# A change to a kernel

A Trainium2 kernel in raw Bass. Each change is traced through the code before it is run; then its result is given, and at the end why.

## The inputs

From the reference program:

~~~python
D_MODEL = 2048
BATCH = 1
SEQ = 256
DEPTH = 1
HEAD_DIM = 64
N_HEADS_SWA = 16
N_KV_SWA = 2
N_HEADS_FOX = 16
WINDOW = 128
BLOCK = 128
D_FF = 5632
CONV_WIDTH = 3
EPS = 1e-6
D_SWA = N_HEADS_SWA * HEAD_DIM
D_KV_SWA = N_KV_SWA * HEAD_DIM
D_FOX = N_HEADS_FOX * HEAD_DIM
D_MIX = D_SWA + D_FOX
D_IN = D_SWA + 2 * D_KV_SWA + 3 * D_FOX + N_HEADS_FOX
HEAD_DIM_2 = 128
DIL_PATTERNS = ((128, 1), (512, 4), (2048, 16))
A_HEADS_PER_GROUP = 4
A_HEADS = A_HEADS_PER_GROUP * len(DIL_PATTERNS)
A_OUT = A_HEADS_PER_GROUP * HEAD_DIM_2
B_HEADS = 8
B_WIDTH = B_HEADS * HEAD_DIM_2
MOBA_BLOCK = 256
MOBA_TOPK = 3
MOBA_CHUNK = 32
N_HEADS_TOTAL = A_HEADS + B_HEADS
N_BUCKETS = 32
MAX_DISTANCE = 2048
D_FF_2 = 4 * D_MODEL
SCALE = HEAD_DIM_2 ** -0.5
A_QKV = 3 * A_HEADS * HEAD_DIM_2
B_QKV = 3 * B_WIDTH
IN_WIDTH = A_QKV + B_QKV + 2 * D_MODEL
_drawn_inputs = setup_inputs
def setup_inputs(seed=0):
    out = dict(first_inputs(seed))
    for name, value in second_inputs(seed + 1).items():
        if name != "x":
            out[name + "_2"] = value
    return out
def setup_inputs(seed=0):
    import zlib
    import numpy as np
    out = dict(_drawn_inputs(seed))
    spreads = {}
    factors = {'conv_b': 3.313,
     'g_mix_2': 8.0,
     'q_norm_a_2': 8.0,
     'k_norm_a_2': 8.0,
     'q_norm_b_2': 8.0,
     'k_norm_b_2': 8.0,
     'g_mlp_2': 4.324}
    for name, (base, spread) in spreads.items():
        noise = np.random.default_rng([zlib.crc32(name.encode()), seed]).standard_normal(out[name].shape)
        drawn = base * np.exp(spread * noise) if base else spread * noise
        out[name] = __import__('jax').numpy.asarray(drawn.astype(out[name].dtype))
    for name, factor in factors.items():
        out[name] = (out[name] * factor).astype(out[name].dtype)
    return out
~~~

## The kernel

This version passes the check below. Parts that the changes do not touch are left out, as marked.

~~~python
from contextlib import ExitStack
import numpy as np
import concourse.bass as bass
from concourse import mybir
F32 = mybir.dt.float32
F32R = mybir.dt.float32r
ALU = mybir.AluOpType
ACT = mybir.ActivationFunctionType
AX = mybir.AxisListType
P = 128
T = 256
D = 2048
KT = D // P
EPS = 1e-6
# ... lines 15 to 17 left out
N_SWA = 16
N_KV = 2
N_FOX = 16
# ... lines 21 to 45 left out
HEADS_IT = 5
# ... lines 47 to 148 left out
        before = self.start[p - 1] // self.blocks + AHEAD if p else AHEAD - 1
        return range(before + 1, until + 1)
def make_stages():
# ... lines 152 to 157 left out
    for c, n in enumerate(CHUNKS1):
# ... lines 159 to 167 left out
class Chain:
    def __init__(self, eng, sem, per, index):
        self.eng, self.sem, self.per, self.base, self.n = eng, sem, per, index * per, 0
    def __call__(self, ins):
        ins.then_inc(self.sem, 1)
        self.n += 1
        self.eng.wait_ge(self.sem, self.base + self.n)
    def end(self):
        assert self.n == self.per, (self.n, self.per)
def build(nc, dram, out):
# ... lines 178 to 185 left out
    with ctx:
        def sb(name, shape, dt=F32):
            return ctx.enter_context(nc.sbuf_tensor(name, shape, dt))
        def sem(name):
            return ctx.enter_context(nc.semaphore(name))
# ... lines 191 to 211 left out
        ms = sb("ms", [P, 8])
        rs = sb("rs", [P, 8])
# ... lines 214 to 217 left out
        eps = sb("eps", [P, 1])
# ... lines 219 to 238 left out
        def in2_acc(g, h):
            return ((SB[2], SB[3]), G)[g % 2][h]
# ... lines 241 to 244 left out
        def token_banks(it):
            return (SB[2], SB[3]) if it % 2 == 0 else (SB[0], SB[4])
# ... lines 247 to 256 left out
        def mix_banks(p):
            return ((G[0], G[1]), (SB[2], SB[3]), (SB[0], SB[4]), (SB[1], MB))[p]
        def mix_steps(k):
            return [due for f in range(MIX_PARTS[2]) if mix_block(f)[0] == k for due in mix_due(f)]
        def gate(p, half):
            return heads[:, (2 * p + half) * 512:(2 * p + half + 1) * 512]
        def in2_scores(g):
            return SB[0] if g % 2 == 0 else SB[4]
        TURN_A = (0, 4, 1)
        def turn_bank(it, s):
            return SB[TURN_A[s]] if s < 3 else in2_scores(5 * it + s)
        upbf = upb[:, :, :].rearrange("p a t -> p (a t)")
        decay = [upbf[:, i * 384:(i + 1) * 384] for i in range(2)]
        def hb(i, n=T):
            return heads[:, i * T:i * T + n]
        q_swa, q_fox, k_fox, k_swa = (hb(i) for i in range(4))
        b_fox = hb(6)
        forget = hb(4, 2 * T)
        bias_swa = [hb(7), hb(8)]
        qk = [hb(2 * s, 2 * T) for s in range(5)]
        ub = [heads[:, i * 258:(i + 1) * 258] for i in range(4)]
        cv = [heads[:, 4 * 258 + i * T:4 * 258 + (i + 1) * T] for i in range(4)]
        yT = y[:, :, :].rearrange("p (h k) t -> p h (k t)", h=2)
        yflat = y[:, :, :].rearrange("p k t -> p (k t)")
        probs = [yflat[:, s * 384:(s + 1) * 384] for s in range(5)]
        probsT = [yflat[:, (5 + s) * 384:(6 + s) * 384] for s in range(5)]
        ident = cs[:, CS["ident"]:CS["ident"] + P]
        ones = cs[:, CS["ones"]:CS["ones"] + P]
        triu = cs[:, CS["triu"]:CS["triu"] + P]
        def cst(name, n=1):
            return cs[:, CS[name]:CS[name] + n]
        def par(name, k=0, n=1):
            o = PV[name]
            if isinstance(k, int):
                return pv[:, o + k:o + k + n]
            return pv[:, bass.ds(k + o, n)]
        G = [ctx.enter_context(nc.psum_tensor(f"G{i}", [P, 512], F32)) for i in range(2)]
        SB = [ctx.enter_context(nc.psum_tensor(f"SB{i}", [P, 512], F32)) for i in range(5)]
        MB = ctx.enter_context(nc.psum_tensor("MB", [P, 512], F32))
        landed = [sem(f"landed{i}") for i in range(RAW_SLOTS)]
        landed8 = [sem(f"landed_in2_{i}") for i in range(8)]
        hi_done, lo_done = sem("hi_done"), sem("lo_done")
        unit_used = sem("unit_used")
        mt_done = sem("mt_done")
        tmp_done = sem("tmp_done")
        summed = sem("summed")
        ev_done = sem("ev_done")
        gains_in, const_in, masks_in = sem("gains_in"), sem("const_in"), sem("masks_in")
        x_in = [sem(f"x_in{j}") for j in range(4)]
        bias_in = [sem(f"bias_in{i}") for i in range(5)]
        prep = sem("prep")
        rows_in_sb, rows_out, rows_ps = sem("rows_in_sb"), sem("rows_out"), sem("rows_ps")
        bias_used = sem("bias_used")
# ... lines 310 to 315 stand in the diff
        t_mm, t_copy, o_mm, o_sq, o_acc, og_done = (
            sem(f"att1_{n}") for n in ("turned", "copied", "outputs", "squares", "added", "gained"))
        pos_done, v_mm, v_copy = sem("pos_done"), sem("v_turned"), sem("v_copied")
        smax_c, pre_c = sem("maxima_step"), sem("sink_added")
        z_c, lf_mm, lf_copy, c_mm, c_done = (sem(f"forget_{n}") for n in ("step", "turned", "copied", "summed", "ready"))
        forget_out, forget_in = sem("forget_rows_out"), sem("forget_rows_in")
        maxima2, exps2, recips2, probs2, turned2, copied2, outputs2, join2 = (
            sem(f"att2_{n}") for n in ("maxima", "exps", "recips", "probs", "turned", "copied", "outputs", "join"))
        scores2 = sem("att2_scores")
        copied2_third = sem("att2_third_copied")
        hn_sq, hn_mm, hn_ms, hn_pow, hn_done, hn_k = (
            sem(f"head_norm_{n}") for n in ("sq", "turned", "ms", "pow", "done", "keys"))
        y_step, sqy, sqa, yg = sem("y_step"), sem("y_squared"), sem("squares_added"), sem("y_gained")
        u_scaled, conv_step, gelu_done, u_used, u_done = (
            sem(f"hidden_{n}") for n in ("scaled", "conv", "gelu", "product", "copied"))
        r_done = sem("relu_squared")
        sig_done, mix_c, mixed_done = sem("sigmoid_done"), sem("gated"), sem("mixed_done")
        mix_half, mix_turned = sem("mix_first_half"), sem("mix_turned")
        x_added, res_dve, x_done = (sem(f"x_{n}") for n in ("added", "residual", "done"))
        stored = sem("stored")
        back_mm, back_added = sem("turned_back"), sem("added_back")
        low_mm, low_step = sem("low_products"), sem("low_scaled")
        NORM_BEFORE = {"up1_0": (3,), "in2": (5,)}
        NORM_IN = {"pre": 0, "up1_0": 4, "in2": 6, "up2_0": 7}
        GAIN = {0: "pre_mix", 1: "pre_ffn", 2: "g_mix2", 4: "g_mlp2"}
        FILL = {"pre": 0, "up1_0": 1, "in2": 2, "out2": 3, "up2_0": 4}
        ACC_DONE = {0: (nfold, 5), 4: (nfold, 10), 6: (nfold, 15), 1: (o_acc, 15), 2: (o_acc, 16),
                    3: (sqa, KT - 1), 5: (sqa, 2 * (KT - 1)), 7: (sqa, 3 * (KT - 1))}
        FILL_IN = {3: (3, 1, 4), 5: (3, 1, 4)}
        ATTENTION_TILES = 16 + A_SLOTS + B_HEADS
        GROUP = {"A": (0, (0, 1, 2)), "3": (1, (3,)), "4": (2, (4,))}
        ST_NOW = [None, None, None, None]
        def tile_of(tensor, i):
            if isinstance(i, int):
                return tensor[:, i, :]
            return tensor[:, bass.ds(i, 1), :].rearrange("p a t -> p (a t)")
        def splits_when(st, it, p, last):
            if isinstance(it, int) and (st.name, it) in (("out2", 0), ("up1_0", 1)):
                return "after"
            if isinstance(it, int) and (st.name, it, p) == ("in1", 0, 2):
                return "after"
            if isinstance(it, int) and it == 0 and st.name == "out1":
                return "after"
            return "after" if is_wide(st, it) and p == WIDE[st.name] - 1 or st.name == "pre" and p else "before"
        APART = ("out1", f"dn1_{len(CHUNKS1) - 1}", "out2", f"dn2_{F2T // KT - 1}")
        def apart(st, p, last):
            return last and p == st.nm - 1 and st.name in APART
        def input_of(st, p):
            on_a = st.name == "out1" or st.name[:3] in ("dn1", "up2")
            return aS if on_a else hS
        def is_wide(st, it):
            return st.wide and isinstance(it, int) and it == 0
        def accumulator(st, it, p):
            if st.name == "pre" and p == 2:
                return SB[2]
            if is_wide(st, it) and st.name == "up1_0":
                return (G[st.bank(0)], G[st.bank(1)], SB[2], SB[3])[p]
            if is_wide(st, it):
                return (G[st.bank(0)], SB[2], SB[3], G[st.bank(1)])[p]
# ... lines 375 to 385 left out
        def scaled(eng, chain, a, b):
            tiles = slice(a, b)
            r = SB[1][:, 0:T].unsqueeze(1).to_broadcast([P, b - a, T])
            chain(eng.tensor_tensor(y[:, tiles, :], y[:, tiles, :], r, ALU.mult))
# ... lines 390 to 392 left out
        COPIED = {n: i + 1 for i, n in enumerate((0, 1, 2, 4, 6, 7))}
# ... lines 394 to 396 left out
        def product(eng, st, name, it):
# ... lines 398 to 405 left out
            eng.tensor_tensor(o, cv[p - 1], cv[p], ALU.mult).then_inc(u_used, 1)
# ... lines 407 to 454 left out
        for _c, _n in enumerate(CHUNKS1):
# ... lines 456 to 496 left out
        def _(sp):
# ... lines 498 to 546 left out
            for st in stages:
# ... lines 548 to 552 left out
                def one(it):
                    for k in range(1 if st.name == "pre" else 0, st.units):
                        if st.name == "in2":
                            turn, at = divmod(k, 3 * HEADS_IT)
                            if at == (5 if turn else 0):
                                if turn:
                                    sp.wait_ge(bias_used, 5 * (turn - 1) + 3)
                                load_bands(turn, range(3))
                            if at == 11:
                                if turn:
                                    sp.wait_ge(bias_used, 5 * turn)
                                load_bands(turn, range(3, 5))
# ... lines 565 to 585 left out
        for c, n in enumerate(CHUNKS1):
# ... lines 587 to 593 left out
        NORMS = [("x", D), (0, N_SWA * HD1), (1, N_FOX * HD1), (0, D), ("x", D), (0, D), ("x", D), (0, D)]
# ... lines 595 to 597 left out
        def _(pe):
            def mm(o, w, m, start, stop):
                return pe.matmul(o, w, m, start=start, stop=stop, skip_group_check=False)
            def idle_work(n):
                for _ in range(n):
                    mm(SB[3][:, 0:T], ident, cs[:, 0:T], True, True)
# ... lines 604 to 716 left out
            def turn_mixed(it, halves):
                for m in range(4):
                    for half in halves:
                        o = m % 2 * T + half * P
                        end = pe.transpose((SB[0], SB[4])[m // 2][:, o:o + P], gate(0, half)[:, m * P:(m + 1) * P], ident)
# ... lines 722 to 902 left out
            def norm_sums(n):
                src, _ = NORMS[n]
# ... lines 905 to 910 left out
                for c in range(2):
                    total = y[:, 0, c * P:(c + 1) * P] if src == "x" else acc[:, src, c * P:(c + 1) * P]
                    end = mm(SB[4 * c][:, 0:1], total, ones[:, 0:1], True, not split_sum)
                    if c == 0 and n in (3, 5):
                        end.then_inc(unit_used, 1)
                if split_sum:
# ... lines 917 to 919 left out
                    for c in range(2):
                        end = mm(SB[4 * c][:, 0:1], sq2[:, c * P:(c + 1) * P], ones[:, 0:1], False, True)
                end.then_inc(nsum, 1)
                if n in FILL_IN:
                    idle_work(FILL_IN[n][1])
            def norm_spread(n):
                pe.wait_ge(npow, n + 1)
# ... lines 927 to 930 left out
                for c in range(2):
                    end = mm(SB[1][:, c * P:(c + 1) * P], rs[:, c:c + 1].to_broadcast([P, P]), ident, True, True)
# ... lines 933 to 935 left out
            def scores(b, it):
# ... lines 937 to 941 left out
                for par_ in range(2):
                    at = slice(64 * par_, 64 * par_ + 64)
                    bank = SB[2 * b + par_]
# ... lines 945 to 947 left out
            def turn(bank, pr):
# ... lines 949 to 951 left out
            def step(name, it):
# ... lines 953 to 961 left out
                elif name == "P2":
                    pe.wait_ge(z_c, 6)
                    pe.wait_ge(rows_in_sb, 1)
                    for c in range(2):
                        end = pe.transpose(SB[4][:, c * P:(c + 1) * P], sq[:, T + c * P:T + (c + 1) * P], ident)
                    end.then_inc(lf_mm, 1)
                elif name == "P3":
                    pe.wait_ge(lf_copy, 1)
                    mm(SB[4][:, 0:P], og[:, 0, 0:P], triu, True, True)
                    mm(SB[4][:, P:T], og[:, 0, 0:P], ones, True, False)
                    mm(SB[4][:, P:T], og[:, 0, P:T], triu, False, True).then_inc(c_mm, 1)
                elif name in ("S0", "S1") and ST_NOW[0] == "in1":
                    scores(int(name[1]), it)
                elif name == "V":
# ... lines 976 to 978 left out
                    for c in range(2):
                        end = pe.transpose(SB[4][:, c * P:(c + 1) * P], vT[:, c * P:(c + 1) * P], ident)
                    end.then_inc(v_mm, 1)
                elif name in ("T0", "T1"):
                    b = int(name[1])
                    pe.wait_ge(s_norm, 2 * it + b + 1)
                    for s in (2 * b, 2 * b + 1):
                        end = turn(SB[s], probs[s])
# ... lines 987 to 1000 left out
                elif name[0] == "B":
# ... lines 1002 to 1014 left out
                    for c in range(4):
                        bank, at = (SB[1], in2_scores(h))[c // 2], c % 2 * P
# ... lines 1017 to 1026 left out
                elif name[0] == "T":
                    b, ss = GROUP[name[1]]
                    pe.wait_ge(probs2, 3 * it + b + 1)
                    for s in ss:
                        end = turn(turn_bank(it, s), probs[s])
# ... lines 1032 to 1044 left out
            for _ in range(9):
                mm(SB[3][:, 0:T], pv[:, 0:P], pv[:, 0:T], True, True)
            for st in stages:
# ... lines 1048 to 1050 left out
                if st.name == "in1":
                    pe.wait_ge(masks_in, 32)
                    mm(SB[4][0:A_HEADS + B_HEADS, 0:N_DIST], tab[0:N_BUCKETS + 4, 0:A_HEADS + B_HEADS],
# ... lines 1054 to 1062 left out
        def _(act):
# ... lines 1064 to 1112 left out
            def mtile(st, it, p, last):
# ... lines 1114 to 1125 left out
                if last and p == 0 and st.next and st.next.name in NORM_BEFORE:
                    act.activation(warm[:, :], eps[:, 0:1], ACT.Sqrt)
# ... lines 1128 to 1137 left out
                scale = HD1 ** -0.5 if st.name == "in1" and p < 2 else 1.0
                act.activation(tmp[:, st.bank(p), :], accumulator(st, it, p)[:, T:], ACT.Copy, scale=scale).then_inc(tmp_done, 1)
# ... lines 1140 to 1142 left out
                if st.name == "pre" and p == 2:
# ... lines 1144 to 1146 left out
                    act.activation(sq2[:, :], sq2[:, :], ACT.Ln, bias=1.0).then_inc(z_c, 1)
            def exps(slots, nms_):
                for s, m in zip(slots, nms_):
                    for n, cols in ((0, slice(0, P)), (1, slice(P, P + T))):
                        end = act.activation(probs[s][:, cols], probs[s][:, cols], ACT.Exp, bias=nm[:, m, n:n + 1],
                                             accum_out=den[:, s, n:n + 1])
                return end
            def scales(slots, nms_):
                for s, m in zip(slots, nms_):
                    for n, cols in ((0, slice(0, P)), (1, slice(P, P + T))):
                        end = act.activation(probs[s][:, cols], probs[s][:, cols], ACT.Copy, scale=rden[:, m, n:n + 1])
                return end
            def step(name, it):
                if name[:6] == "spread":
                    spread(int(name[6]))
                elif name[0] == "Y":
# ... lines 1163 to 1175 left out
                    if stage != "out2":
                        act.activation(tile_of(y, m), tile_of(y, m), ACT.Copy,
                                       scale=par("post_mix" if stage == "out1" else "post_ffn", m)).then_inc(yg, 1)
                elif name[0] == "H":
# ... lines 1180 to 1184 left out
                    act.activation(tile_of(aS, m)[:, 0:T], tile_of(x, m), ACT.Copy, scale=par("g_mlp2", m)).then_inc(h_hi, 1)
# ... lines 1186 to 1196 left out
                elif name == "V":
                    act.wait_ge(v_mm, it + 2)
                    act.activation(vN[:, 1, :, :].rearrange("p a b -> p (a b)"), SB[4][:, 0:T], ACT.Copy).then_inc(v_copy, 1)
                elif ST_NOW[1] == "in1" and name[0] == "S":
# ... lines 1201 to 1203 left out
                    if b == 0:
                        for j in range(2):
                            act.activation(esk[:, j, :], nm[:, j, :], ACT.Exp, bias=par("sinks", 8 * j + it))
# ... lines 1207 to 1218 left out
                    act.activation(sq2[:, :], MB[:, 0:T], ACT.Square).then_inc(o_sq, 1)
                elif name[0] == "G":
                    p = int(name[1])
                    c = int(ST_NOW[1][4])
                    i = 2 * sum(CHUNKS1[:c]) + it * 4 + p
                    act.wait_ge(conv_step, 3 * i + 3)
                    act.activation(cv[p], cv[p], ACT.Gelu_apprx_tanh).then_inc(gelu_done, 1)
                elif name == "Q":
                    act.wait_ge(mt_done, ST["in2"].g(0, it) + 1)
                    if it == 0:
                        act.wait_ge(npow, 7)
                    else:
                        act.wait_ge(hn_ms, it)
                    unread = [sq2[:, :], vT[:, :], acc[:, 1, :]]
                    for c, h, part in in2_parts(it):
                        if part == 2:
                            continue
                        square = unread.pop()
                        for half in range(2):
                            junk = square[:, half * P:(half + 1) * P]
                            at = in2_column(h, part, half)
                            end = act.activation(junk, in2_acc(it, half)[:, c * P:(c + 1) * P], ACT.Square,
                                                 scale=rs[:, half:half + 1], accum_out=ssq[:, at:at + 1])
                    end.then_inc(hn_sq, 1)
                    for c, h, part in in2_parts(it):
                        if part < 2:
                            continue
                        for half in range(2):
                            end = act.activation(vN[:, h % HEADS_IT, half, :], in2_acc(it, half)[:, c * P:(c + 1) * P], ACT.Copy,
                                                 scale=rs[:, half:half + 1])
                    end.then_inc(tmp_done, 1)
                elif name[0] == "B":
                    s = int(name[1])
                    act.wait_ge(hn_mm, 5 * it + s + 1)
                    act.activation(qk[s][:, T:], in2_scores(5 * it + s)[:, 0:T], ACT.Copy, scale=par("ka" if s < 3 else "kb")).then_inc(hn_k, 1)
                elif name in ("S2", "S3", "S4"):
                    b, ss = GROUP["A" if name == "S2" else name[1]]
                    act.wait_ge(maxima2, 3 * it + b + 1)
                    exps(ss, [ss[0]] * len(ss)).then_inc(exps2, 1)
                elif name[0] == "D":
                    b, ss = GROUP[name[1]]
                    act.wait_ge(recips2, 3 * it + b + 1)
                    scales(ss, [ss[0]] * len(ss)).then_inc(probs2, 1)
                elif name == "TA":
                    act.wait_ge(turned2, 3 * it + 1)
                    act.activation(probsT[2], turn_bank(it, 2)[:, 0:384], ACT.Copy).then_inc(copied2_third, 1)
                elif name[0] == "O":
                    b, ss = GROUP[name[1]]
                    act.wait_ge(outputs2, 3 * it + b + 1)
                    act.activation(tile_of(aS, it if b == 0 else A_SLOTS + 2 * it + b - 1)[:, 0:T], MB[:, 0:T],
                                   ACT.Copy).then_inc(a_hi, 1)
            def root(n):
# ... lines 1271 to 1277 stand in the diff
                act.wait_ge(nbc, n + 1)
                act.activation(rsb[:, src if n in (1, 2) else 0, :], SB[1][:, 0:T], ACT.Copy).then_inc(ncopy, 1)
            def fill_x(f, n):
                def leading(j):
                    for t in range(4 * j, 4 * j + 4):
                        wait_x(act, n, t)
                        act.activation(hS[:, t, 0:T], x[:, t, :], ACT.Copy, scale=par(GAIN[f], t)).then_inc(h_hi, 1)
                def squares(j):
                    act.activation(y[:, 4 * j:4 * j + 4, :], x[:, 4 * j:4 * j + 4, :], ACT.Square).then_inc(nsq, 1)
                if f == 0:
                    act.wait_ge(gains_in, 16)
                    for j in range(4):
                        if j >= 2:
                            split(stages[0], 0, 0, (j - 2,))
                        leading(j)
                    split(stages[0], 0, 1)
                    squares(0)
                    squares(1)
                    split(stages[0], 0, 2)
                    squares(2)
                    squares(3)
                else:
                    for j in range(4):
                        leading(j)
                        squares(j)
            def mix_stage(st):
                for it in range(st.iters):
                    last = it == st.iters - 1
                    for k in range(st.units):
                        if it == 0:
                            ST_NOW[1] = "in2"
                            for name, of in mix_steps(k):
                                step(name, of)
                            ST_NOW[1] = st.name
                        look_ahead(st, it, k)
                        if it and k == 1:
                            act.wait_ge(mix_turned, it)
                            for pair in range(2):
                                t = 4 * (it - 1) + 2 * pair
                                act.activation(y[:, t:t + 2, :], (SB[0], SB[4])[pair][:, :].rearrange("p (m t) -> p m t", m=2),
                                               ACT.Copy).then_inc(mixed_done, 2)
                        if k in (4, 8):
                            p = k // 4 - 1
                            act.wait_ge(mt_done, st.g(it, p) + 1)
                            for half in range(2):
                                end = act.activation(gate(p, half), mix_banks(p)[half][:, :], ACT.Sigmoid,
                                                     scale=rs[:, half:half + 1])
                            end.then_inc(sig_done, 1)
                        if last and k == 8:
                            act.wait_ge(mixed_done, MIX_KEPT)
                            for t in range(0, MIX_KEPT, 4):
                                act.activation(hS[:, t:t + 4, 0:T], y[:, t:t + 4, :], ACT.Copy).then_inc(h_hi, 4)
                act.wait_ge(mix_turned, st.iters)
                for pair in range(2):
                    t = MIX_KEPT + 2 * pair
                    act.activation(hS[:, t:t + 2, 0:T], (SB[0], SB[4])[pair][:, :].rearrange("p (m t) -> p m t", m=2),
                                   ACT.Copy).then_inc(h_hi, 2)
            act.wait_ge(half_set, 2)
            act.activation(warm[:, :], nhalf[:, 0:1], ACT.Copy)
            for st in stages:
# ... lines 1338 to 1344 left out
                if st.name == "in1":
                    act.wait_ge(rows_ps, 1)
                    act.activation(bias5[0:A_HEADS + B_HEADS, :, :].rearrange("h a b -> h (a b)")[:, 0:N_DIST],
                                   SB[4][0:A_HEADS + B_HEADS, 0:N_DIST], ACT.Copy).then_inc(rows_in_sb, 1)
# ... lines 1349 to 1356 left out
        def _(dve):
# ... lines 1358 to 1439 left out
            def read_apart(st, it, p):
# ... lines 1441 to 1443 left out
                if st.name == "out1":
                    m = it * 4 + p // 2
                    dve.tensor_tensor(low, low, rsb[:, 1, :], ALU.mult).then_inc(low_step, 1)
# ... lines 1447 to 1449 left out
                    dve.tensor_tensor(og[:, 1, :], high, rsb[:, 1, :], ALU.mult).then_inc(ev_done, 1)
# ... lines 1451 to 1475 left out
            def read_out(st, it, p):
# ... lines 1477 to 1482 left out
                def times_rms(dest):
# ... lines 1484 to 1486 left out
                    dve.tensor_tensor(dest, dest, rsb[:, 0, :], ALU.mult).then_inc(ev_done, 1)
# ... lines 1488 to 1493 left out
                if name == "pre":
                    if p < 2:
                        scaled_to((k_swa, vT[:, :])[p])
                    else:
# ... lines 1498 to 1503 left out
                        dve.scalar_tensor_tensor(sq2[:, :], z, -1.0, z, ALU.mult, ALU.min).then_inc(z_c, 1)
# ... lines 1505 to 1507 left out
                        dve.tensor_scalar(lf, lf, cst("sgn"), None, ALU.mult).then_inc(z_c, 1)
                elif name == "in1":
                    if p < 2:
                        dve.scalar_tensor_tensor((q_swa, q_fox)[p], A, HD1 ** -0.5, B, ALU.mult, ALU.add).then_inc(summed, 1)
# ... lines 1512 to 1514 left out
                elif name == "out1":
# ... lines 1516 to 1519 left out
                    c = Chain(dve, y_step, 3, m)
# ... lines 1521 to 1523 left out
                    c(dve.tensor_tensor(half, half, rsb[:, p % 2, :], ALU.mult))
# ... lines 1525 to 1548 left out
                elif name[:3] == "up2":
                    scaled_to(ub[p][:, 0:T])
                    self_wait()
                    dve.scalar_tensor_tensor(cv[p], ub[p][:, 0:T], 0.0, ub[p][:, 0:T], ALU.max, ALU.mult).then_inc(r_done, 1)
# ... lines 1553 to 1559 left out
            def step(name, it):
# ... lines 1561 to 1571 left out
                elif name == "L2":
                    dve.wait_ge(lf_mm, 1)
                    dve.tensor_copy(og[:, 0, :], SB[4][:, 0:T]).then_inc(lf_copy, 1)
                elif name == "L3":
                    dve.wait_ge(c_mm, 1)
                    dve.tensor_scalar(b_fox, SB[4][:, 0:T], cst("mB"), cst("cB"), ALU.mult, ALU.add).then_inc(c_done, 1)
                elif st == "in1" and name == "R0":
                    for half in range(2):
                        o = CS["slope"] + 8 * half
                        col = cs[:, o + it:o + it + 1] if isinstance(it, int) else cs[:, bass.ds(it + o, 1)]
                        end = dve.scalar_tensor_tensor(bias_swa[half], cst("dist", T), col, cst("window", T),
                                                       ALU.mult, ALU.add)
# ... lines 1584 to 1591 left out
                elif st == "in1" and name[0] == "S":
# ... lines 1593 to 1597 left out
                    c = Chain(dve, smax_c, 1, q)
                    for par_ in range(2):
                        m = bias_swa[par_] if b == 0 else decay[par_]
                        parts = (m[:, P:T], m[:, 0:T]) if b == 0 else (m[:, 0:P], m[:, P:P + T])
                        end = logits(2 * b + par_, parts, SB[2 * b + par_])
                    c(end)
                    c.end()
                    for s in (2 * b, 2 * b + 1):
                        if b == 0:
                            k = 8 * s + it
                            ns = nsink[:, k:k + 1] if isinstance(k, int) else nsink[:, bass.ds(k, 1)]
                            end = dve.tensor_scalar(nm[:, s, :], mx[:, s, :], -1.0, ns, ALU.mult, ALU.min)
                        else:
                            end = dve.tensor_scalar(nm[:, s, :], mx[:, s, :], -1.0, None, ALU.mult)
                    end.then_inc(s_nm, 1)
                elif st == "in1" and name[0] == "E":
# ... lines 1614 to 1622 left out
                    dve.reciprocal(rden[:, ss, :], src[:, ss, :]).then_inc(s_rden, 1)
                elif name in ("T0", "T1"):
                    b = int(name[1])
                    dve.wait_ge(t_mm, 2 * it + b + 1)
                    dve.tensor_copy(probsT[2 * b], SB[2 * b][:, 0:384])
                    dve.tensor_copy(probsT[2 * b + 1], SB[2 * b + 1][:, 0:384]).then_inc(t_copy, 1)
                elif name in ("O0", "O1"):
# ... lines 1630 to 1632 left out
                    dve.tensor_scalar(og[:, b, :], MB[:, 0:T], par("grp", 8 * b + it), None, ALU.mult).then_inc(og_done, 1)
# ... lines 1634 to 1641 left out
                elif name[0] == "F" and st[:3] == "up1":
# ... lines 1643 to 1646 left out
                    c = Chain(dve, conv_step, 3, i)
# ... lines 1648 to 1653 left out
                    c(dve.tensor_scalar(cv[p], ub[p][:, 0:T], w(0), w(3), ALU.mult, ALU.add))
                    c(dve.scalar_tensor_tensor(cv[p], ub[p][:, 1:1 + T], w(1), cv[p], ALU.mult, ALU.add))
                    c(dve.scalar_tensor_tensor(cv[p], ub[p][:, 2:2 + T], w(2), cv[p], ALU.mult, ALU.add))
# ... lines 1657 to 1663 left out
                elif name == "Q":
                    columns = in2_columns(it)
                    dve.wait_ge(hn_sq, it + 1)
                    dve.tensor_scalar(ms5[:, columns], ssq[:, columns], 1.0 / HD2, EPS, ALU.mult, ALU.add).then_inc(hn_ms, 1)
                elif name == "R":
                    dve.wait_ge(hn_pow, it + 1)
                    dve.wait_ge(tmp_done, ST["in2"].t(0, it) + 1)
                    for c, h, part in in2_parts(it):
# ... lines 1672 to 1675 left out
                        for half in range(2):
                            to = (2 * part + half) * P
                            at = in2_column(h, part, half)
                            end = dve.tensor_scalar(in2_normed(h)[:, to:to + P], in2_acc(it, half)[:, c * P:(c + 1) * P],
                                                    rs[:, half:half + 1], rs5[:, at:at + 1], ALU.mult, ALU.mult)
                    end.then_inc(ev_done, 1)
                elif name[0] == "B":
                    s = int(name[1])
                    dve.wait_ge(hn_mm, 5 * it + s + 1)
                    dve.tensor_scalar(qk[s][:, 0:T], SB[1][:, 0:T], gqs[:, 0:1] if s < 3 else gqs[:, 1:2], None,
                                      ALU.mult).then_inc(hn_done, 1)
                elif name[0] == "S":
                    s = int(name[1])
                    h = 5 * it + s
                    dve.wait_ge(scores2, h + 1)
                    dve.wait_ge(bias_in[s], 16 * it + 16)
                    carry_waits(s)
                    logits(s, (bias5[:, s, ::-1][:, P:T], bias5[:, s, ::-1][:, 0:T]), in2_scores(h)).then_inc(bias_used, 1)
                    if s >= 2:
                        b, ss = GROUP["A" if s == 2 else str(s)]
                        q = 3 * it + b
                        dve.wait_ge(bias_used, h + 1)
                        src = mx[:, s, :]
                        if s == 2:
                            dve.tensor_reduce(mjoin[:, :], mx[:, 0:3, :].rearrange("p s n -> p n s"), AX.X, ALU.max).then_inc(join2, 1)
                            dve.wait_ge(join2, 2 * it + 1)
                            src = mjoin[:, :]
                        dve.tensor_scalar(nm[:, ss[0], :], src, -1.0, None, ALU.mult).then_inc(maxima2, 1)
                elif st == "in2" and name[0] == "D":
                    b, ss = GROUP[name[1]]
                    q = 3 * it + b
                    dve.wait_ge(exps2, q + 1)
                    src = den[:, ss[0], :]
                    if b == 0:
                        dve.tensor_reduce(dsum[:, 0, :], den[:, 0:3, :].rearrange("p s n -> p n s"), AX.X, ALU.add).then_inc(join2, 1)
                        dve.wait_ge(join2, 2 * it + 2)
                        src = dsum[:, 0, :]
                    dve.reciprocal(rden[:, ss[0], :], src).then_inc(recips2, 1)
                elif name[0] == "T":
                    b, ss = GROUP[name[1]]
                    dve.wait_ge(turned2, 3 * it + b + 1)
                    for s in ss[:2]:
                        end = dve.tensor_copy(probsT[s], turn_bank(it, s)[:, 0:384])
                    end.then_inc(copied2, 1)
                elif name[0] == "O":
                    b, ss = GROUP[name[1]]
                    q = 3 * it + b
                    dst = tile_of(aS, it if b == 0 else A_SLOTS + 2 * it + b - 1)
                    dve.wait_ge(a_hi, KT + q + 1)
                    dve.tensor_tensor(dst[:, T:], MB[:, 0:T], dst[:, 0:T].bitcast(F32), ALU.subtract).then_inc(a_ready, 1)
            def norm(n):
                _, width = NORMS[n]
                dve.wait_ge(nsum, n + 1)
# ... lines 1729 to 1734 stand in the diff
                                         ALU.mult, ALU.subtract).then_inc(h_ready, 1)
            def fill_x(f, n):
                if n:
                    dve.wait_ge(nbc, n)
                    dve.wait_ge(yg, KT * (n // 2 - 1))
                    c = Chain(dve, res_dve, RES_STEPS, n // 2 - 2)
                    done = 0
                    for a, b in RESIDUAL:
                        scaled(dve, c, a, b)
                        for t in range(done, a):
                            low_part(hS[:, t, :], t, f)
                        done = a
                        residual(dve, c, a, b)
                        if n == 4 and a == 4:
                            split(ST["up1_0"], 0, AHEAD, (1,))
                        if n == 6 and a in (6, 8):
                            split(ST["in2"], 0, AHEAD, (a // 2 - 1,))
                    for t in range(done, KT):
                        low_part(hS[:, t, :], t, f)
                    c.end()
                    return
                for j in range(4):
                    if j >= 2:
                        split(stages[0], 0, 0, (j - 2,))
                    for t in range(4 * j, 4 * j + 4):
                        low_part(hS[:, t, :], t, f)
            def mix_stage(st):
                def gated(p, half):
                    return dve.tensor_tensor(gate(p, half), gate(p, half), mix_banks(2 + p)[half][:, :], ALU.mult)
                def joined(a, b):
                    return dve.tensor_tensor(heads[:, a * 512:b * 512], heads[:, a * 512:b * 512],
                                             heads[:, (2 + a) * 512:(2 + b) * 512], ALU.add)
                for it in range(st.iters):
                    last = it == st.iters - 1
                    for k in range(st.units):
                        if it == 0:
                            ST_NOW[2] = "in2"
                            for name, of in mix_steps(k):
                                step(name, of)
                            ST_NOW[2] = st.name
                        if last and k == 10:
                            dve.wait_ge(mix_half, 1)
                            dve.wait_ge(sig_done, 2 * it + 2)
                            gated(1, 0).then_inc(mix_c, 1)
                            dve.wait_ge(mix_c, it + 1)
                            dve.wait_ge(ev_done, st.g(it, 2) + 1)
                            joined(0, 1).then_inc(mix_c, 1)
                        if not (last and k == 11):
                            look_ahead(st, it, k)
                        if last and k == 8:
                            dve.wait_ge(mt_done, st.g(it, 1) + 1)
                            for t in range(0, MIX_KEPT, 4):
                                dve.wait_ge(h_hi, KT * FILL["out2"] + t + 4)
                                dve.tensor_tensor(hS[:, t:t + 4, T:], y[:, t:t + 4, :], hS[:, t:t + 4, 0:T].bitcast(F32),
                                                  ALU.subtract).then_inc(h_ready, 4)
                        if k == 9:
                            dve.wait_ge(mt_done, st.g(it, 2) + 1)
                            dve.wait_ge(sig_done, 2 * it + 1)
                            gated(0, 0)
                            gated(0, 1).then_inc(ev_done, 3)
                        if k == 11:
                            dve.wait_ge(mt_done, st.g(it, 3) + 1)
                            dve.wait_ge(sig_done, 2 * it + 2)
                            if not last:
                                gated(1, 0)
                            gated(1, 1).then_inc(ev_done, 1)
                            dve.wait_ge(ev_done, st.g(it, 3) + 1)
                            joined(1 if last else 0, 2).then_inc(mix_c, 1)
                for pair in range(2):
                    t = MIX_KEPT + 2 * pair
                    dve.wait_ge(h_hi, KT * FILL["out2"] + t + 2)
                    dve.tensor_tensor(hS[:, t:t + 2, T:], (SB[0], SB[4])[pair][:, :].rearrange("p (m t) -> p m t", m=2),
                                      hS[:, t:t + 2, 0:T].bitcast(F32), ALU.subtract).then_inc(h_ready, 2)
                look_ahead(st, st.iters - 1, st.units - 1)
            dve.wait_ge(gains_in, 16)
            dve.tensor_scalar(nsink[:, :], par("sinks", 0, N_SWA), -1.0, None, ALU.mult)
            dve.tensor_scalar(gqs[:, 0:1], par("qa"), HD2 ** -0.5, None, ALU.mult)
            dve.tensor_scalar(gqs[:, 1:2], par("qb"), HD2 ** -0.5, None, ALU.mult)
            dve.memset(acc[:, :, :], 0.0).then_inc(prep, 1)
            dve.wait_ge(prep, 1)
            n_memset = 1
# ... lines 1816 to 1823 stand in the diff
                    n = NORM_IN[st.name]
                    fill_x(FILL[st.name], n)
                    if st.name == "pre":
                        split(st, 0, 1)
                        fold(dve, n, 0, 1)
                        split(st, 0, 2)
                        fold(dve, n, 1, 5)
                    if st.name == "in2":
                        look_ahead(st, 0, 1)
                        look_ahead(st, 0, 2)
                    if st.name == "up1_0":
                        fold(dve, n, 0, 3)
                        split(st, 0, AHEAD + 1)
                    elif st.name == "in2":
                        fold(dve, n, 0, 5)
                if st.name == "out1":
                    n_memset += 1
                if st.name in (last1, "out2"):
                    dve.wait_ge(nsum, {last1: 4, "out2": 6}[st.name])
                    n_memset += 1
                    dve.memset(acc[:, 0, :], 0.0).then_inc(prep, 1)
                    dve.wait_ge(prep, n_memset)
                if st.name == "up1_0":
                    for i in range(4):
                        end = dve.memset(ub[i][:, 0:2], 0.0)
                    n_memset += 1
                    end.then_inc(prep, 1)
                    dve.wait_ge(prep, n_memset)
                ST_NOW[2] = st.name
                if st.name == "in2":
                    in2_stage(st)
                elif st.name == "mix2":
                    mix_stage(st)
                else:
                    run_stage(dve, st, step, mtile)
# ... lines 1859 to 1865 stand in the diff
            def power(n):
                pool.wait_ge(nms, n + 1)
                pool.tensor_tensor(rs[:, 0:2], ms[:, 0:2], nhalf[:, 0:2], ALU.pow).then_inc(npow, 1)
            def step(name, it):
                st = ST_NOW[3]
                if name[0] == "Y":
                    before = {"out1": 0, last1: 1, "out2": 2}[st]
                    if isinstance(it, int) and it == 3 and name == "Y3":
                        return
                    i = it * 4 + (int(name[1]) + KT * before)
                    pool.wait_ge(sqy, i + 1)
                    if w0(i - before):
                        pool.wait_ge(sqa, i - before)
                    pool.tensor_tensor(acc[:, 0, :], acc[:, 0, :], sq2[:, :], ALU.add).then_inc(sqa, 1)
                elif name[0] == "X":
                    p = int(name[1])
                    first = 2 * sum(CHUNKS1[:int(st[4])])
                    i = first + it * 4 + p
                    if isinstance(i, int) and i == 0:
                        pool.wait_ge(ncopy, COPIED[NORM_IN["up1_0"]])
                    pool.wait_ge(ev_done, ST[st].g(it, p) + 1)
                    if w0(i - 3):
                        pool.wait_ge(conv_step, 3 * (i - 3))
                    pool.tensor_tensor(ub[p][:, 2:2 + T], upb[:, p, :], rsb[:, 0, :],
                                       ALU.mult).then_inc(u_scaled, 1)
                elif name[0] == "M":
                    if not last_product(st, name, it):
                        product(pool, st, name, it)
            def forget_bands(iters):
                pool.wait_ge(c_done, 1)
                pool.dma_start(forget_rows, b_fox[0:N_FOX, :]).then_inc(forget_out, 16)
                pool.wait_ge(forget_out, 16)
                for it in range(iters):
                    if it:
                        pool.wait_ge(pos_done, 2 * it)
                    rows = bass.AP(forget_rows.tensor, 2 * it * T, [[0, P], [1, 2 * T]])
                    pool.dma_start(forget, rows).then_inc(forget_in, 16)
            for st in stages:
                if st.name == "in1":
                    forget_bands(st.iters)
                for n in (1, 2) if st.name == "out1" else ():
                    power(n)
                if st.name in NORM_IN:
                    n = NORM_IN[st.name]
                    power(n)
                ST_NOW[3] = st.name
                if st.name == "in2":
                    for g in range(GROUPS_IN2):
                        columns = in2_columns(g)
                        pool.wait_ge(hn_ms, g + 1)
                        pool.tensor_tensor(rs5[:, columns], ms5[:, columns], nhalf[:, 0:columns.stop - columns.start],
# ... lines 1917 to 1949 left out
def distance_rows():
# ... lines 1951 to 1954 left out
    for g, (window, r) in enumerate(GROUPS):
# ... lines 1956 to 1970 left out
def lay_out(a):
# ... lines 1972 to 1988 left out
    for c, n in enumerate(CHUNKS1):
# ... lines 1990 to 2035 left out
~~~

## The check

Each version is built for the chip and then run in the instruction-level simulator with its race detector on. The run must end, and the outputs must be finite and agree with the reference within bounds. A version can fail by a data race, a semaphore race, a deadlock, NaN or inf, wrong values, a read of memory that it has not written, or a refusal by the build. The simulator fills memory that was never written with NaN and refuses most reads of bytes that still belong to an earlier tile.

## Change 1, to the kernel above

~~~diff
--- before.py
+++ after.py
@@ -310,6 +310,7 @@
         h_ready, h_hi = sem("h_ready"), sem("h_hi")
         a_ready, a_hi = sem("a_ready"), sem("a_hi")
         half_set = sem("half_set")
+        root_step = sem("root_step")
         nsq, nfold, nsum, nms, npow, nbc, ncopy = (
             sem(f"norm_{n}") for n in ("sq", "fold", "sum", "ms", "pow", "spread", "copied"))
         s_mm, s_nm, s_exp, s_rden, s_norm = (sem(f"att1_{n}") for n in ("scores", "maxima", "exps", "recips", "probs"))
@@ -1271,7 +1272,7 @@
                 act.wait_ge(nsum, n + 1)
                 for c in range(2):
                     end = act.activation(ms[:, c:c + 1], SB[4 * c][:, 0:1], ACT.Sqrt, bias=eps[:, 0:1],
-                                         scale=1.0 / NORMS[n][1])
+                                         scale=0.25 / NORMS[n][1])
                 end.then_inc(nms, 1)
             def spread(n):
                 src, _ = NORMS[n]
@@ -1729,6 +1730,17 @@
                 for c in range(2):
                     end = dve.tensor_scalar(ms[:, c:c + 1], SB[4 * c][:, 0:1], 1.0 / width, EPS, ALU.mult, ALU.add)
                 end.then_inc(nms, 1)
+            def heron(n):
+                dve.wait_ge(nsum, n + 1)
+                for c in range(2):
+                    dve.tensor_scalar(ms[:, 2 + c:3 + c], SB[4 * c][:, 0:1], 0.25 / NORMS[n][1], 0.25 * EPS, ALU.mult, ALU.add)
+                dve.wait_ge(nms, n + 1)
+                c = Chain(dve, root_step, 4, (n - 3) // 2)
+                c(dve.reciprocal(ms[:, 4:6], ms[:, 0:2]))
+                c(dve.tensor_tensor(ms[:, 4:6], ms[:, 4:6], ms[:, 2:4], ALU.mult))
+                c(dve.tensor_tensor(ms[:, 4:6], ms[:, 4:6], ms[:, 0:2], ALU.add))
+                c(dve.reciprocal(rs[:, 0:2], ms[:, 4:6]))
+                c.end()
             def low_part(dst, t, f):
                 dve.wait_ge(h_hi, t + (KT * f + 1))
                 dve.scalar_tensor_tensor(dst[:, T:], tile_of(x, t), par(GAIN[f], t), dst[:, 0:T].bitcast(F32),
@@ -1816,8 +1828,7 @@
             for st in stages:
                 for n in NORM_BEFORE.get(st.name, ()):
                     split(st, 0, AHEAD, (0, 1) if st.name == "in2" else (0,))
-                    dve.wait_ge(nms, n + 1)
-                    dve.reciprocal(rs[:, 0:2], ms[:, 0:2]).then_inc(npow, 1)
+                    heron(n)
                 if st.name == "in1":
                     dve.wait_ge(masks_in, 32)
                 if st.name in ("pre", "up1_0", "in2"):
@@ -1859,7 +1870,7 @@
         @block.gpsimd
         def _(pool):
             pool.memset(nhalf[:, :], -0.5).then_inc(half_set, 1)
-            pool.memset(eps[:, :], EPS).then_inc(half_set, 1)
+            pool.memset(eps[:, :], 0.25 * EPS).then_inc(half_set, 1)
             pool.wait_ge(half_set, 2)
             def mtile(st, it, p, last):
                 pass
~~~

### Trace

1. The hunks, in order.
 - Hunk 1 adds the semaphore `root_step`.
 - Hunk 2, ACT `root(n)`: the Sqrt scale goes from a full to a quarter mean. It reads `SB[0]`, `SB[4]` column 0 and writes `ms[:, 0:2]`.
 - Hunk 3 adds `heron(n)` on DVE. It reads `SB[0]`, `SB[4]` column 0, writes `ms[:, 2:6]` and `rs[:, 0:2]`, waits on `nsum` and `nms`, and increments `root_step`.
 - Hunk 4 replaces `dve.wait_ge(nms, n + 1)` and `dve.reciprocal(rs[:, 0:2], ms[:, 0:2]).then_inc(npow, 1)` with `heron(n)`.
 - Hunk 5 sets `eps` to `0.25 * EPS`.

2. Is the arithmetic right? Let m = sum/width + EPS. ACT gives h = sqrt(sum·0.25/width + 0.25·EPS) = sqrt(m)/2. DVE gives q = m/4 in `ms[:, 2:4]`. The chain computes 1/h, then q/h = sqrt(m)/2, then adds h to give sqrt(m), then takes the reciprocal into `rs`. This is one Heron step from 2h, since (2h + m/(2h))/2 = h + q/h. `rs` is 1/sqrt(m), as before.

3. Who else reads `eps`? The printed readers are `root`, where the quarter value belongs, and `act.activation(warm[:, :], eps[:, 0:1], ACT.Sqrt)`, a dummy operation. DVE `norm(n)` uses the literal EPS and writes a full mean for `pool.tensor_tensor(... ALU.pow)`, so those norms are untouched. `nhalf` is still -0.5, and the two `half_set` increments remain. The bias change closes on the printed lines.

4. Shapes and ranges. `ms = sb("ms", [P, 8])`, and the highest column used is 5. `rs[:, 0:2]` is within [P, 8]. Each `tensor_scalar` has one PSUM input and an SBUF output, which VectorE permits. The chained operands all lie in SBUF at partition 0, so no quadrant rule is involved. Nothing is out of bounds.

5. Chain accounting. `NORM_BEFORE = {"up1_0": (3,), "in2": (5,)}`, so n is 3, then 5. Indices are (3-3)//2 = 0 and (5-3)//2 = 1, and bases are 0 and 4. The first run waits for 1, 2, 3, 4 and the second for 5, 6, 7, 8. Each makes four calls, so `assert self.n == self.per` holds. `root_step` has one producer and one waiter, with the increments spaced by waits. No semaphore race arises there.

6. Are reads within the chain ordered? `ms[:, 2:4]` is written by the two tensor_scalars. The first reciprocal follows them on DVE and its `root_step` increment is awaited before the multiply reads those columns. The Trainium skill calls VectorE a strict FIFO, and says one intervening DVE op or a semaphore removes the stale read. Reading `ms[:, 0:2]` follows `dve.wait_ge(nms, n + 1)`, which ACT meets. Each later link has its own wait. These reads are ordered.

7. Are the PSUM reads safe? `root(n)` on ACT and `heron(n)` on DVE both start from `nsum >= n + 1`, and both read `SB[0]` and then `SB[4]` in column 0. No wait orders one engine against the other before those reads. The PSUM page of the Trainium skill counts ScalarE and VectorE reads in one bank and quadrant at once as a collision. DVE may arrive later, since `split` precedes heron, so overlap depends on timing. Two reads alter no bytes. This remains a possible bank conflict and not a certain one.

8. Which increments left with the replaced line? It carried `.then_inc(npow, 1)`. In the new code every chained instruction does `ins.then_inc(self.sem, 1)` with `self.sem` = `root_step`. `c.end()` only asserts. No line of `heron`, nor the line after its call, `if st.name == "in1":`, raises `npow`. The question is whether another producer supplies the count.

9. Producers of `npow`. Pool's `power(n)` runs `pool.wait_ge(nms, n + 1)` and increments once. It is called for n = 0 at "pre", for 1 and 2 at "out1", and then for `NORM_IN` entries 4, 6 and 7. That makes 6 increments for 8 norms. Norms 3 and 5 came from the removed DVE line, which made the 8 complete.

10. Consumers around norm 3. After "out1", `npow` = 3. PE's `norm_spread(n)` opens with `pe.wait_ge(npow, n + 1)`, so n = 3 needs 4. DVE's `fill_x(1, 4)` at "up1_0" begins with `dve.wait_ge(nbc, n)`, that is `nbc >= 4`, which means four spreads including norm 3's. The calls of `norm_spread` are in left-out lines, but this count needs the fourth one.

11. Could `power(4)` supply the missing fourth increment? It waits for `nms >= 5`. The fifth `nms` comes from norm 4, whose producers wait for `nsum >= 5`. `ACC_DONE` ties norm 4's sum to `(nfold, 10)`, so the folds of the second squares must finish. DVE issues `fold(dve, n, 0, 3)` for up1_0 only after `fill_x` returns. `fill_x` is held at `nbc >= 4`, PE is held at `npow >= 4`, and Pool is held at `nms >= 5`. The circle closes: PE waits for Pool, Pool for norm 4's mean, that mean for DVE's folds, and DVE for PE's spread.

12. First trips of that circle in numbers: `heron(3)` completes with `root_step` = 4 and correct `rs`; `npow` stays 3, `nbc` stays 3. Norm 5 is never reached. Had it been, the same loss would recur: ACT's in2 "Q" step waits `npow >= 7`, which counts norms 0 to 6 with both DVE increments in it.

13. Weighing: values, ranges and chain counts hold. The unordered two-engine read of `SB[0]` and `SB[4]` is a possible conflict, earlier in time but dependent on overlap and on whether read against read is reported. The lost `npow` increment stops PE, DVE and Pool at up1_0 on every schedule. The forecast is a hang at the spread of norm 3.

Verdict before the run: it deadlocks (chance of passing: 3 in 100).

### Result

The version failed with a data race.

~~~text
PsumBankConflict: PSUM bank conflict (core 0): Activation READ(SB0) and the earlier DVE READ(SB0) both use PSUM bank 2, partitions 0-31, and nothing orders them: the earlier instruction is DVE instruction #627 and engine Activation is only synchronized with DVE instructions through #625.
Prior Instruction I-19145 : DVE TensorScalarPtr wait:S[norm_sum]>=4 out=[dt.float32@ms_set+2:[[8, 128], [1, 1]]] in=[dt.float32@SB0_set:[[512, 128], [1, 1]], 0.0001220703125, 0.00000025] op0=AluOpType.mult reverse0=False op1=AluOpType.add reverse1=False apply_transpose=False is_tensor_scalar_addr=False is_scalar_tensor_tensor=False is_tensor_tensor_scan=False negate_second_output=False 
Current Instruction I-14607 : ACT Activation wait:S[norm_sum]>=4 out=[dt.float32@ms_set:[[8, 128], [1, 1]]] in=[dt.float32@SB0_set:[[512, 128], [1, 1]], dt.float32@eps_set:[[1, 128], [1, 1]], 0.0001220703125, 0] func=ActivationFunctionType.Sqrt 
~~~

## Trying a fix

Step 7 found this: with only `norm_sum` >= 4 awaited, DVE #627 and ACT both read `SB0`, bank 2, partitions 0-31; ACT knows DVE through #625. `heron` must wait for `nms` first. Step 8's lost `npow` increment also needs restoring.

~~~diff
--- before.py
+++ after.py
@@ -1733,13 +1733,13 @@
             def heron(n):
                 dve.wait_ge(nsum, n + 1)
+                dve.wait_ge(nms, n + 1)
                 for c in range(2):
                     dve.tensor_scalar(ms[:, 2 + c:3 + c], SB[4 * c][:, 0:1], 0.25 / NORMS[n][1], 0.25 * EPS, ALU.mult, ALU.add)
-                dve.wait_ge(nms, n + 1)
-                c = Chain(dve, root_step, 4, (n - 3) // 2)
+                c = Chain(dve, root_step, 3, (n - 3) // 2)
                 c(dve.reciprocal(ms[:, 4:6], ms[:, 0:2]))
                 c(dve.tensor_tensor(ms[:, 4:6], ms[:, 4:6], ms[:, 2:4], ALU.mult))
                 c(dve.tensor_tensor(ms[:, 4:6], ms[:, 4:6], ms[:, 0:2], ALU.add))
-                c(dve.reciprocal(rs[:, 0:2], ms[:, 4:6]))
                 c.end()
+                dve.reciprocal(rs[:, 0:2], ms[:, 4:6]).then_inc(npow, 1)
             def low_part(dst, t, f):
                 dve.wait_ge(h_hi, t + (KT * f + 1))
~~~

ACT increments `nms` after its last read, so both DVE reads follow it. The final reciprocal raises `npow` again, and PE's spread waits for that count after the DVE reads. The chain now has three links, counts 1 to 3 and 4 to 6, matching its assertion. Remaining risks are a left-out PE write to `SB[0]` or `SB[4]` before the spread, and a left-out reader of `eps`; both look unlikely. Chance of passing: 91 in 100.

The patched version passed the check.

The run confirms that the patched version meets the check; it was not run on a chip. The patch cures the read conflict at norms 3 and 5, since both go through `heron`. It gives up the overlap of DVE's two quarter-mean reads with ACT's two Sqrt reads. No run tested the `npow` hunk alone. The forecast's "both look unlikely" is a guess at left-out lines.

## Why change 1 failed

The rule, from the message and the Trainium skill's PSUM page: two engines may not use one PSUM bank and 32-partition quadrant unless something orders them, reads against reads included. Before the change, ACT alone read `SB[0]` and `SB[4]` for norms 3 and 5, and DVE waited for `nms` and then read only `ms` in SBUF.

A chip would be exposed too: the skill reports `PSUM_COLLISION` and mostly wrong data for overlapping ScalarE and VectorE reads. Whether these one-column reads overlap in time on a chip was not run. By the printed waits the lost `npow` increment would also hang the chip at norm 3; the calls of `norm_spread` stand in left-out lines.

The trace in hindsight. Step 7 reached the real cause and then marked it down: "Two reads alter no bytes. This remains a possible bank conflict and not a certain one." The message objects to missing order, and both waits on `nsum` at `n + 1` left the reads of `SB[0]` unordered on any schedule. Both reads also need only `nsum` = 4, so neither depends on the spread that step 11 finds blocked; step 13 noted "earlier in time" and still ranked the hang first. "Alter no bytes" also ignores that the skill gives wrong data for colliding reads.

Step 11's circle is sound on the printed waits, but the run ended at the conflict, so that hang was not seen in a run. The patched version does not have it: `dve.reciprocal(rs[:, 0:2], ms[:, 4:6]).then_inc(npow, 1)` brings the increment back. Step 9's count of 6 Pool increments for 8 norms recounts correctly.

To carry over. When a change makes a second engine access a PSUM bank and quadrant that another engine accesses, reads included, look for waits that order the two accesses, directly or through other engines. Two waits for the same semaphore count do not order them. Where no order exists, rank that fault by where it executes, ahead of a hang that can only come later.
